# Moving the second gate scaling of both SwiGLU up-projections from the Vector engine to GpSimd

A Trainium2 kernel in raw Bass, reviewed for correctness before it was run.

## The reference

~~~python
import jax, jax.numpy as jnp
from jax import lax
import numpy as np
D_MODEL = 1024
BATCH = 1
SEQ = 512
DEPTH = 1
DEC_BATCH = 8
DEC_SEQ = 4
PAST_LEN = 4096
PAGE_SIZE = 128
ML_HEADS = 4
ML_DK = 128
ML_DV = 128
GLA_HEADS = 4
GLA_DK = 64
GLA_DV = 128
GLA_RANK = 16
GLA_TAU = 16.0
MIX_WIDTH = ML_HEADS * ML_DV + GLA_HEADS * GLA_DV
CHUNK = 64
N_MEM = 256
XA_HEADS = 4
XA_DH = D_MODEL // XA_HEADS
D_FF = 2816
EPS = 1e-6
IN_SIZES = (ML_HEADS * ML_DK, ML_HEADS * ML_DK, ML_HEADS * ML_DV, ML_HEADS, ML_HEADS, ML_HEADS * ML_DV,
            GLA_HEADS * GLA_DK, GLA_HEADS * GLA_DK, GLA_HEADS * GLA_DV, GLA_RANK, GLA_HEADS * GLA_DV)
D_IN = sum(IN_SIZES)
kernel_name = 'hymba_mlstm_gla_macaron_memxattn_step'
def _rmsnorm(x, g):
    xf = x.astype(jnp.float32)
    y = xf * lax.rsqrt(jnp.mean(xf * xf, axis=-1, keepdims=True) + EPS)
    return (y * g.astype(jnp.float32)).astype(x.dtype)
def _head_rmsnorm(h, g):
    hf = h.astype(jnp.float32)
    y = hf * lax.rsqrt(jnp.mean(hf * hf, axis=-1, keepdims=True) + EPS)
    return y * g.astype(jnp.float32).reshape(h.shape[-2:])
def _swiglu(x, wg, wu, wd):
    return (jax.nn.silu(x @ wg) * (x @ wu)) @ wd
def _chunk_len(T):
    return CHUNK if T % CHUNK == 0 else T
def _to_chunks(a, L):
    B, T = a.shape[:2]
    return jnp.moveaxis(a.reshape((B, T // L, L) + a.shape[2:]), 1, 0)
def _from_chunks(a):
    a = jnp.moveaxis(a, 0, 1)
    return a.reshape((a.shape[0], a.shape[1] * a.shape[2]) + a.shape[3:])
def _mlstm(q, k, v, i_pre, logf, C0, n0, m0):
    L = _chunk_len(q.shape[1])
    mask = jnp.tril(jnp.ones((L, L), dtype=bool))[None, :, :, None]
    def step(carry, inp):
        C, n, m = carry
        qc, kc, vc, ic, fc = inp
        b = jnp.cumsum(fc, axis=1)
        a = b + m[:, None, :]
        Dm = jnp.where(mask, b[:, :, None, :] - b[:, None, :, :] + ic[:, None, :, :], -jnp.inf)
        mt = jnp.maximum(a, jnp.max(Dm, axis=2))
        w_inter = jnp.exp(a - mt)
        W = jnp.exp(Dm - mt[:, :, None, :])
        s = jnp.einsum('bthd,bshd->btsh', qc, kc) * W
        num = jnp.einsum('btsh,bshv->bthv', s, vc) + w_inter[..., None] * jnp.einsum('bthd,bhdv->bthv', qc, C)
        den = jnp.sum(s, axis=2) + w_inter * jnp.einsum('bthd,bhd->bth', qc, n)
        h = num / jnp.maximum(jnp.abs(den), jnp.exp(-mt))[..., None]
        wL = W[:, -1]
        iL = w_inter[:, -1]
        C_new = iL[..., None, None] * C + jnp.einsum('bsh,bshd,bshv->bhdv', wL, kc, vc)
        n_new = iL[..., None] * n + jnp.einsum('bsh,bshd->bhd', wL, kc)
        return (C_new, n_new, mt[:, -1]), h
    xs = (_to_chunks(q, L), _to_chunks(k, L), _to_chunks(v, L), _to_chunks(i_pre, L), _to_chunks(logf, L))
    init = (C0.astype(jnp.float32), n0.astype(jnp.float32), m0.astype(jnp.float32))
    (C, n, m), h = lax.scan(step, init, xs)
    return _from_chunks(h), C, n, m
def _gla(q, k, v, loga, S0):
    L = _chunk_len(q.shape[1])
    mask = jnp.tril(jnp.ones((L, L), dtype=bool))[None, :, :, None, None]
    def step(S, inp):
        qc, kc, vc, lc = inp
        Bc = jnp.cumsum(lc, axis=1)
        o_inter = jnp.einsum('bthd,bhdv->bthv', qc * jnp.exp(Bc), S)
        decay = jnp.exp(jnp.where(mask, Bc[:, :, None] - Bc[:, None, :], -jnp.inf))
        A = jnp.einsum('bthd,bshd,btshd->btsh', qc, kc, decay)
        o = o_inter + jnp.einsum('btsh,bshv->bthv', A, vc)
        BL = Bc[:, -1]
        S_new = jnp.exp(BL)[..., None] * S + jnp.einsum('bshd,bshv->bhdv', kc * jnp.exp(BL[:, None] - Bc), vc)
        return S_new, o
    xs = (_to_chunks(q, L), _to_chunks(k, L), _to_chunks(v, L), _to_chunks(loga, L))
    S, o = lax.scan(step, S0.astype(jnp.float32), xs)
    return _from_chunks(o), S
def _layer(x, mem_k, mem_v, C0, n0, m0, S0, w):
    Bsz, T, _ = x.shape
    f32 = jnp.float32
    x = x + 0.5 * _swiglu(_rmsnorm(x, w['ffn1_norm_g']), w['ffn1_w_gate'], w['ffn1_w_up'], w['ffn1_w_down'])
    z = _rmsnorm(x, w['mix_norm_g']) @ w['w_in']
    mq, mk, mv, mi, mf, mo, gq, gk, gv, ga, gg = jnp.split(z, np.cumsum(IN_SIZES)[:-1].tolist(), axis=-1)
    mq = mq.reshape(Bsz, T, ML_HEADS, ML_DK).astype(f32)
    mk = mk.reshape(Bsz, T, ML_HEADS, ML_DK).astype(f32) * (ML_DK ** -0.5)
    mv = mv.reshape(Bsz, T, ML_HEADS, ML_DV).astype(f32)
    i_pre = (mi + w['mlstm_b_i']).astype(f32)
    logf = jax.nn.log_sigmoid((mf + w['mlstm_b_f']).astype(f32))
    h_ml, C, n, m = _mlstm(mq, mk, mv, i_pre, logf, C0, n0, m0)
    y_ml = jax.nn.sigmoid(mo.astype(f32)) * _head_rmsnorm(h_ml, w['mlstm_out_g']).reshape(Bsz, T, ML_HEADS * ML_DV)
    gq = gq.reshape(Bsz, T, GLA_HEADS, GLA_DK).astype(f32) * (GLA_DK ** -0.5)
    gk = gk.reshape(Bsz, T, GLA_HEADS, GLA_DK).astype(f32)
    gv = gv.reshape(Bsz, T, GLA_HEADS, GLA_DV).astype(f32)
    loga = jax.nn.log_sigmoid((ga @ w['gla_w_a2'] + w['gla_b_a']).astype(f32)) / GLA_TAU
    loga = loga.reshape(Bsz, T, GLA_HEADS, GLA_DK)
    h_gla, S = _gla(gq, gk, gv, loga, S0)
    y_gla = jax.nn.silu(gg.astype(f32)) * _head_rmsnorm(h_gla, w['gla_out_g']).reshape(Bsz, T, GLA_HEADS * GLA_DV)
    y_mix = jnp.concatenate([y_ml, y_gla], axis=-1).astype(x.dtype)
    x = x + y_mix @ w['w_out']
    q = (_rmsnorm(x, w['xattn_norm_g']) @ w['xattn_w_q']).reshape(Bsz, T, XA_HEADS, XA_DH)
    s = jnp.einsum('bthd,bmhd->bhtm', q.astype(f32), mem_k.astype(f32)) * (XA_DH ** -0.5)
    p = jax.nn.softmax(s, axis=-1)
    o = jnp.einsum('bhtm,bmhd->bthd', p, mem_v.astype(f32)).reshape(Bsz, T, D_MODEL).astype(x.dtype)
    x = x + o @ w['xattn_w_o']
    x = x + 0.5 * _swiglu(_rmsnorm(x, w['ffn2_norm_g']), w['ffn2_w_gate'], w['ffn2_w_up'], w['ffn2_w_down'])
    return x, C.astype(C0.dtype), n.astype(n0.dtype), m.astype(m0.dtype), S.astype(S0.dtype)
def setup_inputs(seed: int = 0) -> dict:
    key = jax.random.key(seed)
    ks = list(jax.random.split(key, 40))
    ctr = [0]
    def nrm(shape, scale=1.0):
        k = ks[ctr[0]]
        ctr[0] += 1
        return scale * jax.random.normal(k, shape, jnp.float32)
    def gain(n):
        return 1.0 + 0.02 * nrm((DEPTH, n))
    d = {}
    d['x_prompt'] = nrm((BATCH, SEQ, D_MODEL))
    d['x_sample'] = nrm((DEC_BATCH, DEC_SEQ, D_MODEL))
    d['mem_prompt'] = nrm((BATCH, N_MEM, D_MODEL))
    d['cache_mem_k'] = nrm((DEPTH, DEC_BATCH, N_MEM, XA_HEADS, XA_DH))
    d['cache_mem_v'] = nrm((DEPTH, DEC_BATCH, N_MEM, XA_HEADS, XA_DH))
    d['state_mlstm_c'] = nrm((DEPTH, DEC_BATCH, ML_HEADS, ML_DK, ML_DV), 0.3)
    d['state_mlstm_n'] = nrm((DEPTH, DEC_BATCH, ML_HEADS, ML_DK), 0.3)
    d['state_mlstm_m'] = nrm((DEPTH, DEC_BATCH, ML_HEADS))
    d['state_gla_s'] = nrm((DEPTH, DEC_BATCH, GLA_HEADS, GLA_DK, GLA_DV), 0.3)
    d['ffn1_norm_g'] = gain(D_MODEL)
    d['ffn1_w_gate'] = nrm((DEPTH, D_MODEL, D_FF), D_MODEL ** -0.5)
    d['ffn1_w_up'] = nrm((DEPTH, D_MODEL, D_FF), D_MODEL ** -0.5)
    d['ffn1_w_down'] = nrm((DEPTH, D_FF, D_MODEL), D_FF ** -0.5)
    d['mix_norm_g'] = gain(D_MODEL)
    d['w_in'] = nrm((DEPTH, D_MODEL, D_IN), D_MODEL ** -0.5)
    d['mlstm_b_i'] = nrm((DEPTH, ML_HEADS), 0.1)
    d['mlstm_b_f'] = jnp.linspace(3.0, 6.0, ML_HEADS, dtype=jnp.float32)[None, :] + nrm((DEPTH, ML_HEADS), 0.1)
    d['mlstm_out_g'] = gain(ML_HEADS * ML_DV)
    d['gla_w_a2'] = nrm((DEPTH, GLA_RANK, GLA_HEADS * GLA_DK), GLA_RANK ** -0.5)
    d['gla_b_a'] = nrm((DEPTH, GLA_HEADS * GLA_DK), 0.1)
    d['gla_out_g'] = gain(GLA_HEADS * GLA_DV)
    d['w_out'] = nrm((DEPTH, MIX_WIDTH, D_MODEL), MIX_WIDTH ** -0.5)
    d['xattn_norm_g'] = gain(D_MODEL)
    d['mem_norm_g'] = gain(D_MODEL)
    d['xattn_w_q'] = nrm((DEPTH, D_MODEL, D_MODEL), D_MODEL ** -0.5)
    d['xattn_w_k'] = nrm((DEPTH, D_MODEL, D_MODEL), D_MODEL ** -0.5)
    d['xattn_w_v'] = nrm((DEPTH, D_MODEL, D_MODEL), D_MODEL ** -0.5)
    d['xattn_w_o'] = nrm((DEPTH, D_MODEL, D_MODEL), D_MODEL ** -0.5)
    d['ffn2_norm_g'] = gain(D_MODEL)
    d['ffn2_w_gate'] = nrm((DEPTH, D_MODEL, D_FF), D_MODEL ** -0.5)
    d['ffn2_w_up'] = nrm((DEPTH, D_MODEL, D_FF), D_MODEL ** -0.5)
    d['ffn2_w_down'] = nrm((DEPTH, D_FF, D_MODEL), D_FF ** -0.5)
    d['final_norm_g'] = 1.0 + 0.02 * nrm((D_MODEL,))
    return d
def reference(x_prompt, x_sample, mem_prompt, cache_mem_k, cache_mem_v, state_mlstm_c, state_mlstm_n,
              state_mlstm_m, state_gla_s, ffn1_norm_g, ffn1_w_gate, ffn1_w_up, ffn1_w_down, mix_norm_g, w_in,
              mlstm_b_i, mlstm_b_f, mlstm_out_g, gla_w_a2, gla_b_a, gla_out_g, w_out, xattn_norm_g, mem_norm_g,
              xattn_w_q, xattn_w_k, xattn_w_v, xattn_w_o, ffn2_norm_g, ffn2_w_gate, ffn2_w_up, ffn2_w_down,
              final_norm_g):
    layer_w = dict(ffn1_norm_g=ffn1_norm_g, ffn1_w_gate=ffn1_w_gate, ffn1_w_up=ffn1_w_up, ffn1_w_down=ffn1_w_down,
                   mix_norm_g=mix_norm_g, w_in=w_in, mlstm_b_i=mlstm_b_i, mlstm_b_f=mlstm_b_f,
                   mlstm_out_g=mlstm_out_g, gla_w_a2=gla_w_a2, gla_b_a=gla_b_a, gla_out_g=gla_out_g, w_out=w_out,
                   xattn_norm_g=xattn_norm_g, mem_norm_g=mem_norm_g, xattn_w_q=xattn_w_q, xattn_w_k=xattn_w_k,
                   xattn_w_v=xattn_w_v, xattn_w_o=xattn_w_o, ffn2_norm_g=ffn2_norm_g, ffn2_w_gate=ffn2_w_gate,
                   ffn2_w_up=ffn2_w_up, ffn2_w_down=ffn2_w_down)
    Bp = x_prompt.shape[0]
    dt = x_prompt.dtype
    xp, xs = x_prompt, x_sample
    mk_l, mv_l, cp_l, np_l, mp_l, sp_l, cs_l, ns_l, ms_l, ss_l = [], [], [], [], [], [], [], [], [], []
    for l in range(DEPTH):
        w = {name: arr[l] for name, arr in layer_w.items()}
        mem_n = _rmsnorm(mem_prompt, w['mem_norm_g'])
        mem_k_p = (mem_n @ w['xattn_w_k']).reshape(Bp, N_MEM, XA_HEADS, XA_DH)
        mem_v_p = (mem_n @ w['xattn_w_v']).reshape(Bp, N_MEM, XA_HEADS, XA_DH)
        c0 = jnp.zeros((Bp, ML_HEADS, ML_DK, ML_DV), dt)
        n0 = jnp.zeros((Bp, ML_HEADS, ML_DK), dt)
        m0 = jnp.zeros((Bp, ML_HEADS), dt)
        s0 = jnp.zeros((Bp, GLA_HEADS, GLA_DK, GLA_DV), dt)
        xp, c_p, n_p, m_p, s_p = _layer(xp, mem_k_p, mem_v_p, c0, n0, m0, s0, w)
        xs, c_s, n_s, m_s, s_s = _layer(xs, cache_mem_k[l], cache_mem_v[l], state_mlstm_c[l], state_mlstm_n[l],
                                        state_mlstm_m[l], state_gla_s[l], w)
        mk_l.append(mem_k_p)
        mv_l.append(mem_v_p)
        cp_l.append(c_p)
        np_l.append(n_p)
        mp_l.append(m_p)
        sp_l.append(s_p)
        cs_l.append(c_s)
        ns_l.append(n_s)
        ms_l.append(m_s)
        ss_l.append(s_s)
    y_prompt = _rmsnorm(xp, final_norm_g)
    y_sample = _rmsnorm(xs, final_norm_g)
    return (y_prompt, y_sample, jnp.stack(mk_l), jnp.stack(mv_l), jnp.stack(cp_l), jnp.stack(np_l),
            jnp.stack(mp_l), jnp.stack(sp_l), jnp.stack(cs_l), jnp.stack(ns_l), jnp.stack(ms_l), jnp.stack(ss_l))
_drawn_inputs = setup_inputs
def setup_inputs(seed=0):
    import zlib
    import numpy as np
    out = dict(_drawn_inputs(seed))
    spreads = {}
    factors = {'ffn1_norm_g': 3.903,
     'mlstm_b_i': 8.0,
     'mlstm_out_g': 8.0,
     'gla_out_g': 7.518,
     'xattn_norm_g': 8.0,
     'mem_norm_g': 2.911,
     'ffn2_norm_g': 7.805,
     'final_norm_g': 2.747}
    for name, (base, spread) in spreads.items():
        noise = np.random.default_rng([zlib.crc32(name.encode()), seed]).standard_normal(out[name].shape)
        drawn = base * np.exp(spread * noise) if base else spread * noise
        out[name] = __import__('jax').numpy.asarray(drawn.astype(out[name].dtype))
    for name, factor in factors.items():
        out[name] = (out[name] * factor).astype(out[name].dtype)
    return out
~~~

## The kernel before

This version passed the check below.

Parts that the change does not touch are left out, as marked.

~~~python
import concourse.bass as bass
from concourse import mybir
from contextlib import ExitStack
D = 1024
ND = D // 128
TP, B, TS = 512, 8, 4
NS = B * TS
T = TP + NS
HT = T // 2
FF = 2816
NF = FF // 128
H, DK, DV, GK = 4, 128, 128, 64
L = 128
NC = TP // L
MEM = 256
EPS = 1e-6
RANK = 16
LEVELS = 6
TAU = 16.0
Z_GA, Z_GATE, Z_GQ, Z_GK, Z_GV, Z_MQ, Z_MK, Z_MV, Z_MO, Z_GG, NZ = 0, 1, 2, 4, 6, 10, 14, 18, 22, 26, 30
COL_MQ, COL_MI, COL_MF, COL_MO, COL_GQ, COL_GA, COL_GG = 0, 1536, 1540, 1544, 2056, 3080, 3096
C_ID, C_ONE, C_LEVEL, C_CAUSAL = 0, 128, 256, 256 + (LEVELS + 1) * 64
C_RESTART = C_CAUSAL + 128
C_SCAUSAL = C_RESTART + T
C_OWN = C_SCAUSAL + NS
N_CONST = C_OWN + B
G_FFN1, G_MIX, G_XA, G_MEM, G_FFN2, G_FIN, G_ML, G_GLA, G_BA, N_GAIN = 0, 8, 16, 24, 32, 40, 48, 52, 56, 58
LOG_EXP = "natural_log_exp_and_others"
UNIT = 1024
F32, F32R = mybir.dt.float32, mybir.dt.float32r
ALU, ACT, AX = mybir.AluOpType, mybir.ActivationFunctionType, mybir.AxisListType
def build(nc, a, o):
    ctx = ExitStack()
    with ctx:
        sems = {}
        def sem(name):
            if name not in sems:
                sems[name] = ctx.enter_context(nc.semaphore(name))
            return sems[name]
        base = (nc.sbuf_base + 63) // 64 * 64
        AT_X = base
        AT_XN = AT_X + ND * T * 4
        AT_H = AT_XN + 2 * ND * T * 4
        AT_W = AT_H + 2 * NF * T * 4
        AT_MISC = AT_W + 8 * UNIT * 4
        END = AT_MISC + 32000
# ... lines 47 to 54 left out
        xn_lo, _ = at("xn_lo", [128, ND, T], p, F32R)
        h_hi, p = at("h_hi", [128, NF, T], AT_H, F32R)
        h_lo, _ = at("h_lo", [128, NF, T], p, F32R)
        h2_hi, p = at("h2_hi", [128, NF, T], AT_XN, F32R)
        h2_lo, p = at("h2_lo", [128, NF, T], p, F32R)
        xn2_hi, p = at("xn2_hi", [128, ND, T], p, F32R)
        xn2_lo, p = at("xn2_lo", [128, ND, T], p, F32R)
# ... lines 62 to 75 left out
        gains, p = at("gains", [128, N_GAIN], p)
        rinv, p = at("rinv", [128, T], p)
        acc, p = at("acc", [128, T], p)
        sq, sig, hf = [], [], []
        AT_SQ = p
        for n in range(2):
            t_, p = at(f"sq{n}", [128, T], p)
            sq.append(t_)
            t_, p = at(f"sig{n}", [128, T], p)
            sig.append(t_)
# ... lines 86 to 112 left out
        R_U, R_W, R_M, R_WI, R_EM, R_WL, R_B, R_T = range(8)
        E_U, E_B, E_M, E_W, E_T = Z_MV + 1, Z_MV + 2, Z_MV + 3, Z_MO, Z_MO + 1
# ... lines 115 to 193 left out
        K_BUF, V_BUF = (0, 1, 2, 3, 0, 1, 2, 3), (0, 4, 5, 6, 1, 2, 3, 7)
# ... lines 195 to 203 left out
        ps = ctx.enter_context(nc.psum_tensor("ps", [128, 8, 512], F32))
        gg_sig = [sq[0], sig[0], sq[1], sig[1]]
        S_DECAY = 7
        S_DIFF = [9 + 2 * n for n in range(LEVELS + 1)]
        S_QK = [k + 1 for k in S_DIFF]
        S_SCORES = [9] + [k + 2 for k in S_DIFF]
        S_SUM = S_SCORES[-1] + 1
        S_IN, S_OUT, S_ROWS = S_SUM + 1, S_SUM + 2, S_SUM + 3
        S_LOG = 10
        BLOCKS = list(range(Z_MV)) + list(range(Z_MO, NZ)) + list(range(Z_MV, Z_MO))
        TURN = [BLOCKS.index(k) for k in range(NZ)]
# ... lines 215 to 242 left out
        U_UP1, B_UP1 = 0, 1
        U_DN1, B_DN1 = U_UP1 + 2 * NF, B_UP1 + 2 * NF
        B_N2 = B_DN1 + ND
        U_IN, B_IN = U_DN1 + 3 * ND, B_N2 + 1
        assert B_IN % 4 == 2
        U_OUT, B_OUT = U_IN + NZ, B_IN + NZ
        TURNS = ["o0", "o1", "u0", "o2", "u1", "o3", "u2", "m0", "o4", "u3", "o5", "s4", "u4", "m1", "o6", "s5", "u5", "o7"]
        OUT_BUF = [B_OUT + TURNS.index(f"o{d}") for d in range(ND)]
        B_MEM = [B_OUT + TURNS.index(f"m{n}") for n in range(2)]
        B_UPD = [B_OUT + TURNS.index(f"u{n}") for n in range(6)]
        UPD_AT = {1: 0, 2: 1, 3: 2, 4: 3, 5: 4, 6: 5}
        N3_AT = {3: (0,), 5: (1,), 6: (2, 3), 7: (4,), 9: (5,), 13: (6,), 14: (7,)}
        B_N3 = B_OUT + len(TURNS)
        U_KV, B_KV = U_OUT + ND, (B_N3 + 1, B_N3 + 2, B_N3 + 5, B_N3 + 6)
        B_KT = (B_N3 + 3, B_N3 + 4)
        U_XQ, B_XQ = U_KV + 16, B_N3 + 7
        U_XO, B_XO = U_XQ + ND, B_XQ + ND
        B_N4 = B_XO + ND
        U_UP2, B_UP2 = U_XO + ND, B_N4 + 1
        U_DN2, B_DN2 = U_UP2 + 2 * NF, B_UP2 + 2 * NF
        B_N5 = B_DN2 + ND
        U_END = U_DN2 + 3 * ND
        Y_SS = 2 * ((B_DN2 + ND - 1) % 4)
# ... lines 266 to 273 left out
        DN_K = [(0, 8), (8, 15), (15, 22)]
        LAST = [(0, 2 * L), (2 * L, T)]
# ... lines 276 to 279 left out
        def _(sp):
            raw_ready = [sem(f"raw_ready{n}") for n in range(4)]
            lo_done = sem("lo_done")
            sp.dma_start(const[:, 0:C_LEVEL], a["consts"][:, 0:C_LEVEL]).then_inc(sem("const_in"), 16)
            for c in range(NC):
                sp.dma_start(xp_nat[:, c, :], a["x_prompt"][0, c * L:(c + 1) * L, :]).then_inc(sem(f"x_in{c}"), 16)
            def load(slot, src, free):
                if free is not None:
                    sp.wait_ge(lo_done, free)
                kts, cols = src.shape[1], src.shape[2]
                dst = raw[slot][:, 0:kts * cols].rearrange("p (k c) -> p k c", k=kts)
                sp.dma_start(dst, src).then_inc(raw_ready[slot], 16)
            def load_up(n, u0, first=0):
                for k in range(4 * first):
                    load(k, (gate, up)[k % 2][n][:, :, 128 * (k // 2):128 * (k // 2) + 128], None)
                with sp.Fori(0, NF // 2 - first) as i:
                    for k in range(4):
                        w = (gate, up)[k % 2][n]
                        load((u0 + k) % 4, w[:, :, bass.ds(i * 256 + (256 * first + 128 * (k // 2)), 128)],
                             i * 4 + (u0 + 4 * first + k - 3))
            def load_down(n, u0):
                with sp.Fori(0, 2) as i:
                    for k in range(12):
                        lo, hi = DN_K[k % 3]
                        load((u0 + k) % 4, down[n][:, lo:hi, bass.ds(i * 512 + 128 * (k // 3), 128)],
                             i * 12 + (u0 + k - 3))
            def load_blocks(w, u0, bodies, col, step=512):
                with sp.Fori(0, bodies) as i:
                    for k in range(4):
                        load((u0 + k) % 4, w[:, :, bass.ds(i * step + (col + 128 * k), 128)], i * 4 + (u0 + k - 3))
            load_up(0, U_UP1, 1)
            load_down(0, U_DN1)
            load(U_IN % 4, w_in[:, :, COL_GA:COL_GA + 128], U_IN - 3)
            sp.wait_ge(lo_done, U_IN + 1 - 3)
            gate_unit = raw[(U_IN + 1) % 4][:, :].rearrange("p (k c) -> p k c", k=8)
            sp.dma_start(gate_unit[:, :, 0:H], w_in[:, :, COL_MI:COL_MI + H]).then_inc(sem("gate_i_in"), 16)
            sp.wait_ge(sem("gate_i_in"), 16)
            sp.dma_start(gate_unit[:, :, 32:32 + H], w_in[:, :, COL_MF:COL_MF + H])\
              .then_inc(raw_ready[(U_IN + 1) % 4], 16)
            load_blocks(w_in, U_IN + Z_GQ, 2, COL_GQ)
            load_blocks(w_in, U_IN + TURN[Z_MQ], 2, COL_MQ)
            load_blocks(w_in, U_IN + TURN[Z_MO], 2, COL_MO, COL_GG - COL_MO)
            load_blocks(w_in, U_IN + TURN[Z_MV], 1, COL_MQ + 1024)
            load_blocks(w_out, U_OUT, 2, 0)
            for u in range(16):
                w, c, kt = (wk, wv)[u // 8], (u // 4) % 2, 2 * (u % 4)
                load((U_KV + u) % 4, w[:, kt:kt + 2, 512 * c:512 * c + 512], U_KV + u - 3)
            load_blocks(wq, U_XQ, 2, 0)
            load_blocks(wo, U_XO, 2, 0)
            load_up(1, U_UP2)
            load_down(1, U_DN2)
            for c in range(NC):
                sp.wait_ge(sem("y_act"), c + 1)
                sp.wait_ge(sem("y_dve"), c + 1)
                sp.dma_start(o["y_prompt"][0, c * L:(c + 1) * L, :], yf_tok[:, c, :]).then_inc(sem("y_out"), 16)
            sp.wait_ge(sem("y_act"), NC + 1)
            sp.wait_ge(sem("y_dve"), NC + 1)
            sp.dma_start(o["y_sample"].rearrange("b t d -> (b t) d"), yf_s[:, :]).then_inc(sem("y_out"), 16)
            sp.wait_ge(sem("y_out"), 16 * (NC + 1))
        @block.gpsimd
        def _(pool):
            steps = [0]
            def link(ins):
                steps[0] += 1
                ins.then_inc(sem("pool_chain"), 1)
                pool.wait_ge(sem("pool_chain"), steps[0])
            pool.wait_ge(sem("x_in3"), 16)
            pool.dma_start(const[:, C_LEVEL:], a["consts"][:, C_LEVEL:]).then_inc(sem("small_in"), 16)
            pool.dma_start(sel[:, :, :], a["sel"].rearrange("h (k p) -> h k p", k=H)).then_inc(sem("small_in"), 16)
            pool.dma_start(a2w[:, :], a["gla_w_a2"][0]).then_inc(sem("small_in"), 16)
            pool.dma_start(gate_b[0:H, :], a["mlstm_b_i"].rearrange("a h -> h a")).then_inc(sem("small_in"), 16)
            pool.dma_start(gate_b[32:32 + H, :], a["mlstm_b_f"].rearrange("a h -> h a")).then_inc(sem("small_in"), 16)
            pool.dma_start(m0[:, :], a["state_mlstm_m"][0].rearrange("b h -> h b"),
                           allow_slow_non_contiguous=True).then_inc(sem("small_in"), 16)
            pool.wait_ge(sem("evac"), B_IN)
            pool.memset(gla_a[64:128, :, :, 0:64], 0.0).then_inc(sem("zeros_set"), 1)
            pool.wait_ge(sem("zeros_set"), 1)
            pool.wait_ge(sem("norm_inv"), 2)
            pool.memset(lv_acc[:, :, :, :], 0.0).then_inc(sem("zeros_set"), 1)
            c_in = a["state_mlstm_c"][0].rearrange("b h k v -> h k b v")
            s_in = a["state_gla_s"][0].rearrange("b (p r) k v -> p (r k) b v", r=2)
            c_out = o["mlstm_c_s"][0].rearrange("b h k v -> h k b v")
            s_out = o["gla_s_s"][0].rearrange("b (p r) k v -> p (r k) b v", r=2)
            pool.wait_ge(sem("pe_unit"), U_IN + NZ)
            pool.wait_ge(sem("rows_made"), 1)
            for h in range(H):
                pool.dma_start(ring[:, h, :, :], c_in[h]).then_inc(sem("state_in"), 16)
            pool.wait_ge(sem("levels_done"), 1)
            pool.dma_start(s_nrow[:, :], a["state_mlstm_n"][0].rearrange("b h k -> (b h) k"))\
                .then_inc(sem("n_in"), 16)
            for pr in range(2):
                pool.dma_start(gla_ring[:, pr, :, :], s_in[pr]).then_inc(sem("gla_in"), 16)
            pool.memset(s_st[64:128, 0:H:2, :], 0.0).then_inc(sem("zeros_set"), 1)
            pool.wait_ge(sem("zeros_set"), 3)
            pool.memset(s_st[0:64, 1:H:2, :], 0.0).then_inc(sem("zeros_set"), 1)
            pool.wait_ge(sem("zeros_set"), 4)
            pool.memset(s_row0[:, :], 0.0).then_inc(sem("zeros_set"), 1)
            pool.wait_ge(sem("zeros_set"), 5)
            pool.memset(s_row1[:, :], 0.0).then_inc(sem("zeros_set"), 1)
            pool.wait_ge(sem("zeros_set"), 6)
            pool.memset(q_row[:, :, :], 0.0).then_inc(sem("zeros_set"), 1)
            pool.wait_ge(sem("cn_done"), NC)
            pool.wait_ge(sem("gs_done"), NC)
            pool.dma_start(o["mlstm_c_p"][0, 0].rearrange("h k v -> k h v"), cn_st[:, :, 0:DV]).then_inc(sem("st_out"), 16)
            pool.dma_start(o["mlstm_n_p"][0, 0].rearrange("h k -> k h"), cn_st[:, :, DV],
                           allow_slow_non_contiguous=True).then_inc(sem("st_out"), 16)
            pool.dma_start(o["mlstm_m_p"][0, 0].rearrange("(h a) -> h a", a=1), rows[:, R_M, TP - 1:TP])\
                .then_inc(sem("st_out"), 16)
            for h in range(H):
                r = 64 * (h % 2)
                pool.dma_start(o["gla_s_p"][0, 0, h], s_st[r:r + 64, h, :]).then_inc(sem("st_out"), 16)
            pool.dma_start(o["mlstm_m_s"][0].rearrange("b h -> h b"),
                           rows[:, R_M, TP + TS - 1:T:TS], allow_slow_non_contiguous=True)\
                .then_inc(sem("st_out"), 16)
            pool.wait_ge(sem("heads_mm"), 2)
            pool.dma_start(mem_nat[:, :, :], a["mem_prompt"][0].rearrange("(mb p) c -> p mb c", p=128))\
                .then_inc(sem("mem_in"), 16)
            for n in range(6):
                pool.wait_ge(sem("evac"), B_UPD[n] + 1)
                for e in range(2):
                    seqs = slice(4 * (n % 2), 4 * (n % 2) + 4)
                    if n < 4:
                        h = 2 * (n // 2) + e
                        pool.dma_start(c_out[h][:, seqs, :], ring[:, h, seqs, :]).then_inc(sem("state_out"), 16)
                    else:
                        pool.dma_start(s_out[e][:, seqs, :], gla_ring[:, e, seqs, :]).then_inc(sem("state_out"), 16)
                if n == 0:
                    pool.wait_ge(sem("n_new"), 2)
                    pool.dma_start(o["mlstm_n_s"][0].rearrange("b h k -> (b h) k"), s_nrow[:, :]).then_inc(sem("st_out"), 16)
            pool.wait_ge(sem("st_out"), 16 * 9)
            pool.wait_ge(sem("state_out"), 16 * 12)
            pool.sem_inc(sem("mixer_stored"), 1)
            def load_cache(src, b, buf):
                pool.dma_start(kv[buf][:, :, :], src[0, b].rearrange("(mb p) h d -> p mb (h d)", p=128))\
                    .then_inc(sem(f"kv_in{buf}"), 16)
            pool.wait_ge(sem("pe_unit"), U_OUT + ND)
            load_cache(a["cache_mem_k"], 0, K_BUF[0])
            pool.wait_ge(sem("evac"), B_KV[1] + 1)
            pool.dma_start(mem_k_out, mem_k_nat[:, :, :]).then_inc(sem("k_stored"), 16)
            pool.wait_ge(sem("pe_unit"), U_KV + 16)
            for b in (1, 2):
                load_cache(a["cache_mem_k"], b, K_BUF[b])
            pool.wait_ge(sem("evac"), B_KV[3] + 1)
            pool.dma_start(mem_v_out, mem_v_nat[:, :, :]).then_inc(sem("v_stored"), 16)
            pool.wait_ge(sem("mem_kT_mm"), 2)
            pool.wait_ge(sem("k_stored"), 16)
            load_cache(a["cache_mem_k"], 3, K_BUF[3])
            for b in range(4, B):
                pool.wait_ge(sem("kT_mm"), 4 * (b - 3))
                load_cache(a["cache_mem_k"], b, K_BUF[b])
            pool.wait_ge(sem("kT_mm"), 4 * 5)
            load_cache(a["cache_mem_v"], 0, V_BUF[0])
            pool.wait_ge(sem("sc_mm"), NC)
            pool.wait_ge(sem("q_padded"), 1)
            for b in range(1, 4):
                load_cache(a["cache_mem_v"], b, V_BUF[b])
            for b in range(4, 7):
                pool.wait_ge(sem("kT_mm"), 4 * (b + 2))
                load_cache(a["cache_mem_v"], b, V_BUF[b])
            pool.wait_ge(sem("av_mm"), NC)
            pool.wait_ge(sem("v_stored"), 16)
            load_cache(a["cache_mem_v"], 7, V_BUF[7])
        @block.scalar
        def _(act):
            raw_ready = [sem(f"raw_ready{n}") for n in range(4)]
            pe_unit, evac = sem("pe_unit"), sem("evac")
            steps = [0]
            def link(ins):
                steps[0] += 1
                ins.then_inc(sem("act_chain"), 1)
                act.wait_ge(sem("act_chain"), steps[0])
            def split(u0, i=0, per=0):
                act.wait_ge(raw_ready[u0 % 4], 16 * (u0 // 4 + 1) + i * (4 * per))
                if u0 >= 2:
                    act.wait_ge(pe_unit, i * per + (u0 - 1))
                act.activation(w_hi[u0 % 2][:, :], raw[u0 % 4][:, :], ACT.Copy).then_inc(sem("hi_done"), 1)
            def square(r, src, ready, value, i=0, per=0):
                act.wait_ge(ready, value)
                if r >= 2:
                    act.wait_ge(sem("acc_done"), i * per + (r - 1))
                act.activation(sq[r % 2][:, :], src, ACT.Square).then_inc(sem("sq_done"), 1)
            def norm_inverse(g, buf):
                act.preload_act_table_set(LOG_EXP)
                act.wait_ge(sem("norm_mm"), g + 1)
                act.activation(halves(sig[0][:, :]), pair(buf), ACT.Ln, bias=EPS, scale=1.0 / D).then_inc(evac, 1)
                act.wait_ge(evac, buf + 1)
                act.activation(rinv[:, :], sig[0][:, :], ACT.Exp, scale=-0.5).then_inc(sem("norm_inv"), 1)
            def norm_hi(gain, d, ready, value):
                if value:
                    act.wait_ge(ready, value)
                dst = xn2_hi if gain == G_FFN2 else xn_hi
                act.activation(dst[:, d, :], x[:, d, :], ACT.Copy, scale=gains[:, gain + d:gain + d + 1])\
                   .then_inc(sem("xnh_done"), 1)
            act.dma_start(xs_nat[:, :], a["x_sample"].rearrange("b t d -> (b t) d")).then_inc(sem("xs_in"), 16)
            rows_of = [("ffn1_norm_g", G_FFN1, 8), ("mix_norm_g", G_MIX, 8), ("xattn_norm_g", G_XA, 8),
                       ("ffn2_norm_g", G_FFN2, 8), ("final_norm_g", G_FIN, 8),
                       ("mem_norm_g", G_MEM, 8), ("mlstm_out_g", G_ML, 4), ("gla_out_g", G_GLA, 4), ("gla_b_a", G_BA, 2)]
            for name, g, n in rows_of:
                src = a[name] if name == "final_norm_g" else a[name][0]
                act.dma_start(gain_rows[g:g + n, :], src.rearrange("(n p) -> n p", p=128))\
                    .then_inc(sem("gains_in"), 16)
            act.preload_act_table_set(LOG_EXP)
            def x_square(c):
                n = L if c < NC else NS
                src = xp_nat[:, c, :] if c < NC else xs_nat[:, :]
                link(act.activation(x_junk[0:n, :], src, ACT.Square, accum_out=x_ss[0:n, c:c + 1]))
            for c in range(NC):
                act.wait_ge(sem("xT_mm"), c + 1)
                act.activation(x[:, 0:4, c * L:(c + 1) * L], ps[:, 2 * c, :].rearrange("p (d t) -> p d t", d=4), ACT.Copy)\
                   .then_inc(sem("x_act"), 1)
                if c < 2:
                    x_square(c)
            split(0)
            act.wait_ge(sem("x_act"), NC)
            act.wait_ge(sem("xs_made"), 1)
            for d in range(5):
                norm_hi(G_FFN1, d, sem("x_dve"), 0 if d < 4 else NC)
            split(1)
            for d in range(5, ND):
                norm_hi(G_FFN1, d, sem("x_dve"), NC)
            for c in range(2, NC + 1):
                x_square(c)
            split(2)
            norm_inverse(0, B_N1)
            def ffn_up(n, u0, b0):
                def turn(i, k, f0, split_it=True):
                    j = k // 2
                    if split_it:
                        split(u0 + 2 * f0 + k + 2, i, 4)
                    act.wait_ge(evac, i * 4 + (b0 + 2 * f0 + k + 1))
                    if k % 2 == 0:
                        act.activation(sig[j][:, :], sq[j][:, :], ACT.Sigmoid).then_inc(sem("sig_done"), 1)
                    else:
                        fb = bass.ds(i * 2 + (f0 + j), 1) if not isinstance(i, int) else slice(f0 + j, f0 + j + 1)
# ... lines 514 to 517 left out
                if n == 0:
                    for k in range(4):
                        turn(0, k, 0, k > 0)
                    f0 = 2
                with act.Fori(0, (NF - f0) // 2) as i:
                    for k in range(4):
                        turn(i, k, f0)
# ... lines 525 to 713 left out
            kv_evac(3)
            with act.Fori(0, 2) as i:
                for k in range(4):
                    split(U_XQ + k + 2, i, 4)
# ... lines 718 to 777 left out
            def last_square(half):
                lo, hi = LAST[half]
                act.wait_ge(evac if half else sem("x_half"), B_DN2 + ND if half else 1)
                if half == 0:
                    act.wait_ge(sem("acc_done"), 30)
                act.activation(sq[1][:, lo:hi], x[:, ND - 1, lo:hi], ACT.Square).then_inc(sem("sq_done"), 1)
            def final_factor(half):
                cc = (slice(0, 2), slice(2, NC + 1))[half]
# ... lines 786 to 791 left out
                n, dst, q = final_rows(c)
                act.wait_ge(sem("yT_mm"), c + 1)
                act.activation(dst[0:n, 0:512], ps[0:n, q, :], ACT.Copy, scale=y_r[0:n, 1, c:c + 1])\
                   .then_inc(sem("y_act"), 1)
            last_square(0)
            final_factor(0)
            first_half(0)
            last_square(1)
            first_half(1)
            final_factor(1)
            for c in range(2, NC + 1):
                first_half(c)
        @block.vector
        def _(dve):
            pe_unit, evac = sem("pe_unit"), sem("evac")
            steps = [0]
            def link(ins):
                steps[0] += 1
                ins.then_inc(sem("dve_chain"), 1)
                dve.wait_ge(sem("dve_chain"), steps[0])
            def split(u0, i=0, per=0):
                dve.wait_ge(sem("hi_done"), i * per + (u0 + 1))
                dve.tensor_tensor(w_lo[u0 % 2][:, :], raw[u0 % 4][:, :], w_hi[u0 % 2][:, :].bitcast(F32),
                                  ALU.subtract).then_inc(sem("lo_done"), 1)
            def add_square(r):
                dve.wait_ge(sem("sq_done"), r + 1)
                if r % ND == 0:
                    dve.wait_ge(sem("norm_inv"), r // ND + 1)
                    dve.tensor_copy(acc[:, :], sq[r % 2][:, :]).then_inc(sem("acc_done"), 1)
                else:
                    dve.wait_ge(sem("acc_done"), r)
                    dve.tensor_tensor(acc[:, :], acc[:, :], sq[r % 2][:, :], ALU.add).then_inc(sem("acc_done"), 1)
            def norm_lo(g, gain, d):
                hi, lo = (xn2_hi, xn2_lo) if gain == G_FFN2 else (xn_hi, xn_lo)
                dve.wait_ge(sem("xnh_done"), 8 * g + d + 1)
                dve.scalar_tensor_tensor(out=lo[:, d, :], in0=x[:, d, :], scalar=gains[:, gain + d:gain + d + 1],
                                         in1=hi[:, d, :].bitcast(F32), op0=ALU.mult, op1=ALU.subtract)\
                   .then_inc(sem("xnl_done"), 1)
            link(dve.memset(acc[:, TP:T], 0.0))
            for c in range(NC):
                if c == 3:
                    dve.wait_ge(sem("gain_mm"), 1)
                    dve.tensor_copy(gains[:, :], ps[:, 0, 256:256 + N_GAIN])
                    dve.tensor_copy(x[:, :, TP:T], ps[:, 0, 0:ND * NS].rearrange("p (d t) -> p d t", d=ND))\
                       .then_inc(sem("xs_made"), 1)
                dve.wait_ge(sem("xT_mm"), c + 1)
                dve.tensor_copy(x[:, 4:8, c * L:(c + 1) * L], ps[:, 2 * c + 1, :].rearrange("p (d t) -> p d t", d=4))\
                   .then_inc(sem("x_dve"), 1)
            split(0)
            for d in range(5):
                norm_lo(0, G_FFN1, d)
            split(1)
            for d in range(5, ND):
                norm_lo(0, G_FFN1, d)
            for c in range(NC + 1):
                n = L if c < NC else NS
                dve.wait_ge(sem("act_chain"), c + 1)
                dve.tensor_scalar(acc[0:n, c * L:c * L + n], ident[0:n, 0:n], x_ss[0:n, c:c + 1], None, ALU.mult)\
                   .then_inc(sem("ss_diag"), 1)
            split(2)
            dve.wait_ge(sem("norm_inv"), 1)
            def ffn_up(n, u0, b0):
                def turn(i, k, f0, split_it=True):
                    j, p0 = k // 2, NF * n + f0
                    u, b = u0 + 2 * f0, b0 + 2 * f0
                    dve.wait_ge(pe_unit, i * 4 + (u + k + 1))
                    if k % 2 == 0:
                        dve.tensor_tensor(halves(sq[j][:, :]), pair(b0 + k), halves(rinv[:, :]), ALU.mult)\
                           .then_inc(evac, 1)
                        if split_it:
                            split(u + k + 2, i, 4)
                        dve.wait_ge(sem("sig_done"), i * 2 + (p0 + j + 1))
                        dve.tensor_tensor(sq[j][:, :], sq[j][:, :], rinv[:, :], ALU.mult)\
                           .then_inc(sem("gate_scaled"), 1)
                        dve.wait_ge(sem("gate_scaled"), i * 2 + (p0 + j + 1))
                        dve.tensor_tensor(sig[j][:, :], sq[j][:, :], sig[j][:, :], ALU.mult)\
                           .then_inc(sem("gate_done"), 1)
                    else:
                        dve.wait_ge(sem("gate_done"), i * 2 + (p0 + j + 1))
                        dve.tensor_tensor(halves(hf[j][:, :]), pair(b0 + k), halves(sig[j][:, :]), ALU.mult)\
                           .then_inc(evac, 1)
                        split(u + k + 2, i, 4)
                        dve.wait_ge(sem("hh_done"), i * 2 + (p0 + j + 1))
                        fb = slice(f0 + j, f0 + j + 1) if isinstance(i, int) else bass.ds(i * 2 + (f0 + j), 1)
                        dve.tensor_tensor((h_lo, h2_lo)[n][:, fb, :].rearrange("p a t -> p (a t)"), hf[j][:, :],
                                          (h_hi, h2_hi)[n][:, fb, :].bitcast(F32).rearrange("p a t -> p (a t)"),
                                          ALU.subtract).then_inc(sem("hl_done"), 1)
                f0 = 0
                if n == 0:
                    for k in range(4):
                        turn(0, k, 0, k > 0)
                    f0 = 2
                with dve.Fori(0, (NF - f0) // 2) as i:
                    for k in range(4):
                        turn(i, k, f0)
            def add_block(d, buf, scale):
                dve.scalar_tensor_tensor(out=halves(x[:, d, :].rearrange("p a t -> p (a t)")), in0=pair(buf),
                                         scalar=scale, in1=halves(x[:, d, :].rearrange("p a t -> p (a t)")),
                                         op0=ALU.mult, op1=ALU.add).then_inc(evac, 1)
            def block_lo(d, r0, g, gain):
                if gain is not None:
                    norm_lo(g, gain, d)
                add_square(r0 + d)
            def ffn_down(u0, b0, r0, g, gain):
                for k in range(24):
                    if k % 3 == 2:
                        d = k // 3
                        dve.wait_ge(pe_unit, u0 + k + 1)
                        add_block(slice(d, d + 1), b0 + d, 0.5)
                        if k == 23 and gain is not None:
                            split(u0 + k + 2)
                        block_lo(d, r0, g, gain)
                    if k < (23 if gain is not None else 22):
                        split(u0 + k + 2)
            def residual(u0, bufs, r0, g, gain, beside):
                for k in range(ND):
                    dve.wait_ge(pe_unit, u0 + k + 1)
                    add_block(slice(k, k + 1), bufs[k], 1.0)
                    if k == ND - 1:
                        split(u0 + k + 2)
                    block_lo(k, r0, g, gain)
                    if k < ND - 1:
                        split(u0 + k + 2)
                    beside(k)
            def beside_w_out(k):
                if k in (3, 5):
                    n = (k - 3) // 2
                    q = 2 * (B_MEM[n] % 4)
                    for d in range(4):
                        m = 4 * n + d
                        dve.wait_ge(sem("mem_hi_done"), m - m % 2 + 2)
                        ins = dve.scalar_tensor_tensor(out=mem_lo[:, m, :], in0=ps[:, q + d // 2, MEM * (d % 2):MEM * (d % 2) + MEM],
                                                       scalar=gains[:, G_MEM + m:G_MEM + m + 1],
                                                       in1=mem_hi[:, m, :].bitcast(F32), op0=ALU.mult, op1=ALU.subtract)
                    ins.then_inc(evac, 1)
            ffn_up(0, U_UP1, B_UP1)
            ffn_down(U_DN1, B_DN1, 0, 1, G_MIX)
            dve.wait_ge(sem("norm_inv"), 2)
            def row(r, lo=0, hi=T):
                return rows[:, r, lo:hi]
            def by_chunk(r):
                return rows[:, r, 0:TP].rearrange("p (c t) -> p c t", c=NC)
            def by_seq(r):
                return rows[:, r, TP:T].rearrange("p (b t) -> p b t", b=B)
            def make_decay():
# ... lines 937 to 1054 left out
            for k in range(NZ):
                dve.wait_ge(pe_unit, U_IN + k + 1)
                dve.tensor_tensor(halves(z[:, BLOCKS[k], :]), pair(B_IN + k if k < Z_GV else k % 2), halves(rinv[:, :]),
                                  ALU.mult).then_inc(evac, 1)
                if k + 1 < NZ:
# ... lines 1060 to 1180 left out
            def chunk_lo(c):
                dve.wait_ge(sem("ym_hi"), c + 1)
                dve.tensor_tensor(y_lo[:, :, c * L:(c + 1) * L], y_raw[:, :, :],
                                  y_hi[:, :, c * L:(c + 1) * L].bitcast(F32), ALU.subtract).then_inc(sem("ym_lo"), 1)
            il_s = rinv[:, 0:H * B].rearrange("p (h b) -> p h b", h=H)
            def sample_rows():
                dve.wait_ge(sem("zeros_set"), 6)
# ... lines 1188 to 1311 left out
            for k in range(ND):
                dve.wait_ge(pe_unit, U_XQ + k + 1)
                dve.tensor_tensor(halves(xq[:, k, :]), pair(B_XQ + k), halves(rinv[:, :]), ALU.mult).then_inc(evac, 1)
                split(U_XQ + k + 2)
                if k == 1:
# ... lines 1317 to 1426 left out
            def last_square(half):
                lo, hi = LAST[half]
                dve.wait_ge(sem("sq_done"), 32 + half)
                dve.wait_ge(sem("acc_done"), 31 + half)
                dve.tensor_tensor(acc[:, lo:hi], acc[:, lo:hi], sq[1][:, lo:hi], ALU.add).then_inc(sem("acc_done"), 1)
            def second_half(c):
                n, q = L if c < NC else NS, y_set(c)
# ... lines 1434 to 1448 left out
        def _(pe):
# ... lines 1450 to 1494 left out
            LAG, NORM_AT = 5, 6
            XN_MADE = (sem("xnh_done"), sem("xnl_done"))
# ... lines 1497 to 1516 left out
            def blocks(u0, b0, bodies, hi, lo, made=None, base_=0, g=None):
                if made is not None:
# ... lines 1519 to 1521 left out
                    bodies, u0, b0 = bodies - 1, u0 + 4, b0 + 4
                with pe.Fori(0, bodies) as i:
                    for k in range(4):
                        step(u0 + k, b0 + k, hi, lo, i)
            def ffn_down(n, u0, b0, but_last=False):
                def body(i, ks):
                    for k in ks:
# ... lines 1529 to 1532 left out
                        if k < 3:
                            pe.wait_ge(sem("hl_done"), NF * n + hi)
                        unit(u0 + k, b0 + k // 3, (h_hi, h2_hi)[n], (h_lo, h2_lo)[n], lo, hi - lo, k % 3 == 0, k % 3 == 2)
                if but_last:
                    body(0, range(12))
                    body(1, range(9))
                else:
                    with pe.Fori(0, 2) as i:
                        body(i, range(12))
            blocks(U_UP1, B_UP1, NF // 2, xn_hi, xn_lo, XN_MADE, 0, 0)
            ffn_down(0, U_DN1, B_DN1)
            first_two(U_IN, B_IN, xn_hi, xn_lo, XN_MADE, 8, 1)
# ... lines 1545 to 1925 left out
            blocks(U_XO + 4, B_XO + 4, 1, xn_hi, xn_lo)
            blocks(U_UP2, B_UP2, NF // 2, xn2_hi, xn2_lo, XN_MADE, 24, 3)
            def final_transposes(c, blocks_):
                n = L if c < NC else NS
# ... lines 1930 to 1984 left out
_INS = ["x_prompt", "x_sample", "mem_prompt", "cache_mem_k", "cache_mem_v", "state_mlstm_c", "state_mlstm_n",
# ... lines 1986 to 1989 left out
_OUTS = [("y_prompt", (1, TP, D)), ("y_sample", (B, TS, D)), ("mem_k", (1, 1, MEM, H, D // H)),
# ... lines 1991 to 2016 left out
def kernel(**inputs):
    import numpy as _np
    import concourse.bacc as _bacc
    from concourse import mybir as _mybir
    from concourse.bass_utils import run_bass_kernel_spmd as _run
    nc = _bacc.Bacc("TRN2", target_bir_lowering=False, num_devices=1)
    given = {name: _np.ascontiguousarray(inputs[name]) for name in _INS}
    given["consts"], given["sel"] = _constants(_np)
    arrays, a, o = {}, {}, {}
    for name, value in given.items():
        arrays[f"in_{name}"] = value
        a[name] = nc.dram_tensor(f"in_{name}", value.shape, _mybir.dt.from_np(value.dtype), kind="ExternalInput").ap()
    for name, shape in _OUTS:
        o[name] = nc.dram_tensor(f"out_{name}", shape, _mybir.dt.float32, kind="ExternalOutput").ap()
# ... lines 2031 to 2034 left out
~~~

## The change

In each SwiGLU block the gate is multiplied by `rinv` twice: once on leaving PSUM, and once after the sigmoid has read it, so that the up product needs no factor of its own. The second multiply uses only SBUF operands, so it is moved to GpSimd, which has little to do during the up-projections. A small loop `scale_gates(n)` waits for each sigmoid, scales `sq[j]` in place and raises `gate_scaled`. The Vector engine keeps only its wait on that semaphore before it forms gate times sigmoid, which shortens its stream by one pass per feed-forward block.

~~~diff
--- before.py
+++ after.py
@@ -350,8 +350,15 @@
             pool.dma_start(gate_b[0:H, :], a["mlstm_b_i"].rearrange("a h -> h a")).then_inc(sem("small_in"), 16)
             pool.dma_start(gate_b[32:32 + H, :], a["mlstm_b_f"].rearrange("a h -> h a")).then_inc(sem("small_in"), 16)
             pool.dma_start(m0[:, :], a["state_mlstm_m"][0].rearrange("b h -> h b"),
                            allow_slow_non_contiguous=True).then_inc(sem("small_in"), 16)
+            def scale_gates(n):
+                with pool.Fori(0, NF // 2) as i:
+                    for j in range(2):
+                        pool.wait_ge(sem("sig_done"), i * 2 + (NF * n + j + 1))
+                        pool.tensor_tensor(sq[j][:, :], sq[j][:, :], rinv[:, :], ALU.mult)\
+                            .then_inc(sem("gate_scaled"), 1)
+            scale_gates(0)
             pool.wait_ge(sem("evac"), B_IN)
             pool.memset(gla_a[64:128, :, :, 0:64], 0.0).then_inc(sem("zeros_set"), 1)
             pool.wait_ge(sem("zeros_set"), 1)
             pool.wait_ge(sem("norm_inv"), 2)
@@ -438,8 +445,9 @@
                 load_cache(a["cache_mem_v"], b, V_BUF[b])
             pool.wait_ge(sem("av_mm"), NC)
             pool.wait_ge(sem("v_stored"), 16)
             load_cache(a["cache_mem_v"], 7, V_BUF[7])
+            scale_gates(1)
         @block.scalar
         def _(act):
             raw_ready = [sem(f"raw_ready{n}") for n in range(4)]
             pe_unit, evac = sem("pe_unit"), sem("evac")
@@ -859,11 +867,8 @@
                         dve.tensor_tensor(halves(sq[j][:, :]), pair(b0 + k), halves(rinv[:, :]), ALU.mult)\
                            .then_inc(evac, 1)
                         if split_it:
                             split(u + k + 2, i, 4)
-                        dve.wait_ge(sem("sig_done"), i * 2 + (p0 + j + 1))
-                        dve.tensor_tensor(sq[j][:, :], sq[j][:, :], rinv[:, :], ALU.mult)\
-                           .then_inc(sem("gate_scaled"), 1)
                         dve.wait_ge(sem("gate_scaled"), i * 2 + (p0 + j + 1))
                         dve.tensor_tensor(sig[j][:, :], sq[j][:, :], sig[j][:, :], ALU.mult)\
                            .then_inc(sem("gate_done"), 1)
                     else:
~~~

## The check

The check is the build for the chip, then a run in the instruction-level simulator with its race detector on. The run must end, and the outputs must be finite and agree with the reference within bounds. The ways it can end:

A. it passes
B. a data race: two accesses to the same memory (SBUF, PSUM or DRAM) that nothing orders, a PSUM bank conflict among them
C. a semaphore race: a wait that different increments can meet, or an increment or clear that is not ordered with a wait and can change what the wait sees
D. deadlock or hang: instructions wait on each other for ever, whether the build finds the cycle, the simulator stops, or the run times out
E. NaN or inf turns up in an output or on the way
F. wrong values: finite, but they differ from the reference by more than the check allows
G. a read of memory that was never written or still holds another tile's data, or an access out of bounds
H. the build refuses the kernel: no space, an operand or instruction that the hardware rules do not allow, or a check of the builder such as low-precision accumulation
I. the chip stops the program with an error

## The review, before the run

**Trip counts.** The Vector engine's `turn` waits for `gate_scaled` at `i * 2 + (p0 + j + 1)`, with `p0 = NF * n + f0`.
- For n = 0, the peeled turns wait for 1 and 2. The loop with `f0 = 2` runs 10 trips and waits for 3 to 22.
- For n = 1, 11 trips wait for 23 to 44.
- GpSimd runs `Fori(0, NF // 2)`, which is 11 trips of 2, once per layer. It waits for `sig_done` at 1 to 22 and then 23 to 44, and raises `gate_scaled` once each time.

The removed Vector increment was also 44 in total, so no increment is doubled or missing. The peeled first pair needs no peeling on GpSimd, because the values are continuous.

**`sq[j]`.** For block t the order is as follows.
- The Vector engine writes it from PSUM and raises `evac`.
- ScalarE waits for `evac`, reads it in the sigmoid and raises `sig_done`.
- GpSimd waits for `sig_done`, rewrites it and raises `gate_scaled`.
- The Vector engine waits for `gate_scaled` and reads it.

The next write of the same buffer comes later in the Vector stream than that wait. Later users in the down-projection (`square` into `sq[r % 2]`) were already ordered after the Vector read, so they also follow the GpSimd write.

**`sig[j]`.** The Vector engine no longer waits for `sig_done` directly. It reads the sigmoid through `sig_done`, GpSimd, then `gate_scaled`. The `gate_scaled` increment sits on the GpSimd instruction that waited, so the sigmoid has finished. The in-place write of `sig[j]` keeps its `gate_done` wait.

**`rinv`.** GpSimd has no `norm_inv` wait of its own here. The Vector engine waits for `norm_inv` at 1 before `ffn_up(0, ...)`, then evacuates, and GpSimd is downstream of that evacuation. In the second layer the Vector evacuation reads the same `rinv` and must already be ordered after its writer, so the same chain covers GpSimd. The next writer is `norm_inverse`, behind `norm_mm`, which needs squares of x accumulated by the Vector engine after its last `gate_scaled` wait.

**Semaphore races.** Could the increment for t + 1 arrive while the wait for t is open? `sig_done` t + 1 needs the gate evacuation of block t + 1. The Vector engine issues that only after passing `gate_scaled` t, so the chain is strictly serial. The same argument covers the new GpSimd wait on `sig_done`. The `NF * n` base excludes other increments between the layers.

**GpSimd program order.** This is the place that deserves the least trust, because a blocked queue would stall the whole feed-forward.
- `scale_gates(0)` follows the early small loads, whose only wait is `x_in3`. The next wait, `evac` at `B_IN`, lies after the first down-projection, so the loop delays nothing.
- `scale_gates(1)` follows the last cache load, behind `av_mm` and `v_stored`. Attention needs that load before the second feed-forward, and none of the waits before it depends on `ffn_up(1, ...)`. There is no cycle.

**Operands.** `sq` and `rinv` are `[128, T]` tiles with T = 544, allocated with the default dtype that the Vector form used, and all are in SBUF. The Trainium skill's GPSIMD Engine Reference forbids PSUM to this engine but describes `tensor_tensor` on it, with each core handling its own 16 partitions. The in-place multiply maps each element to itself, and no core reads another core's partitions.

**Shared port.** By the Trainium skill's SBUF page, two-input Vector instructions and GpSimd reads contend for a shared interface. The loser waits, so this costs time and does not affect correctness.

**Numerics.** It is the same fp32 product in the same order, so the double-factor algebra is unchanged. No unwritten bytes are read.

**Remaining doubt.** The GpSimd loop with a register-valued wait is new to this engine's block, though the same form runs on the other four engines.

Chances: A 93%, B 2%, C 1%, D 1%, E 0.5%, F 0.5%, G 0.5%, H 1%, I 0.5%.

Forecast: A.

## The result

The version passed the check. It also gave the right result on a Trainium2 chip.

## Which parts matter

Each of these was run through the same check:

- the change without its part at lines 442 to 442 (from `@block.scalar`) of the kernel before: deadlocked ("DeadlockException: Deadlock detected! / simulate(): machine quiescent with 6 timeline(s) still parked — deadlock: /   core 0 I-10040: parked on SemWait { wait: SyncWait { sync_type: semaphore, id: 96, ant_name: Some("barrier_Pool_Activation_PE_DVE_SP_gather"), wait_mode: sem_ge_imm, wait_value: Some(4), wait_reg: None }, receive_overhead_ns: 8 }")
- the change without its part at lines 863 to 865 (from `dve.wait_ge(sem("sig_done"), i * 2 + (p0 + j + 1))`) of the kernel before: failed with a data race ("RaceCondition: Single-core race (core 0) / READ(sq0_71) without proper synchronization with prior op WRITE(sq0_71) which is DVE instruction #25, but this READ is only synchronized with DVE instructions through #24. / Prior Instruction I-2020 : DVE TensorTensor wait:S[sig_done]>=1 out=[dt.float32@sq0_71_set:[[544, 128], [1, 544]]] in=[dt.float32@sq0_71_set:[[544, 128], [1, 544]], dt.float32@rinv_69_set:[[544, 128], [1, 544]]] op=AluOpType.mult  update:S[gate_scaled]++1")

## Why

The check and the chip run decide that it holds. Two runs with a part left out show that both the second call and the Vector deletion are needed.

**Counts.** `scale_gates(n)` makes `NF // 2` = 11 trips of two. It waits for `sig_done` at 1 to 22 for n = 0 and 23 to 44 for n = 1, and raises `gate_scaled` once per wait.

The Vector engine's remaining wait, `i * 2 + (p0 + j + 1)`, covers the same values. For n = 0 the peeled turns wait for 1 and 2, and ten trips with `f0 = 2` wait for 3 to 22. For n = 1 the waits are 23 to 44.

With `scale_gates(1)` left out, `gate_scaled` stops at 22. The first wait of the second `ffn_up`, for 23, then has nothing to meet it. That run deadlocked with six timelines parked. The printed one is parked on a barrier semaphore; the Vector wait is not printed, but the count explains the stall.

**One owner of the scaling.** With the three Vector lines kept, both engines scale `sq[j]` after the same `sig_done` value. The run reported a race on `sq0` against the Vector multiply with `wait:S[sig_done]>=1`. By the formula that is the first turn: i = 0, p0 = 0, j = 0.

The message does not name the reading instruction. The GpSimd multiply fits: `sig_done` orders it after the Vector evacuation, but not after the Vector multiply. That version would also raise `gate_scaled` twice per block and could apply `rinv` twice; the run stopped at the race, so neither was seen.

**`sq[j]` and `sig[j]`.**
- The Vector evacuation writes `sq[j]` and raises `evac`.
- ScalarE waits on `evac`, runs `ACT.Sigmoid` from `sq[j]` into `sig[j]` and raises `sig_done`.
- GpSimd waits on that, rewrites `sq[j]` and raises `gate_scaled` on the multiply itself.
- The Vector engine waits on `gate_scaled` before reading both buffers.

Dropping the direct Vector wait on `sig_done` is sound because GpSimd's multiply comes after that wait. Had GpSimd not waited on `sig_done`, it could have rewritten `sq[j]` under the sigmoid, and the Vector read of `sig[j]` would have lost its order too (not run).

**No run-ahead.** Sigmoid t + 1 needs the evacuation of gate block t + 1. In Vector program order that evacuation follows the `gate_scaled` wait for block t. Neither semaphore therefore gets ahead of an open wait.

**`rinv`.** GpSimd has no `norm_inv` wait in the loop. In the first layer `dve.wait_ge(sem("norm_inv"), 1)` precedes the evacuation that feeds the chain. The corresponding lines before the second layer are not printed; the passing race detector covers them.

**Place in the GpSimd stream.** `scale_gates(0)` stands before `pool.wait_ge(sem("evac"), B_IN)`. The up and down evacuations account for 52 of the increments needed to reach `B_IN`. Placed after that wait, the loop would be held by `evac`, while the Vector engine, at its first `gate_scaled` wait, would be held by the loop (not run).

`scale_gates(1)` stands after the last `load_cache`. Moved ahead of the cache loads, it would wait for `sig_done` of the second feed-forward while withholding data that attention needs first (not run).

**Numerics.** The product, its operands and its place in the formula are unchanged. Both operands are SBUF tiles of T = 544 columns, and the multiply is in place.

**Not settled.** No run left out `scale_gates(0)` or moved either call. No time is shown, so whether the kernel became faster is open.

## On a chip

The chip gave the right result, so correctness there rests on that run. The speed is open: the Trainium skill's GPSIMD Engine Reference puts a two-input elementwise operation at about twice the Vector engine's time, and its SBUF page says two-input Vector operations contend with GpSimd reads for a shared port; no timing is shown.

## The review in hindsight

The forecast of A was right. The deciding steps were the trip count and the ownership chain for `sq[j]`: "It waits for `sig_done` at 1 to 22 and then 23 to 44, and raises `gate_scaled` once each time", and "no increment is doubled or missing". The two runs with a part left out break exactly these: one leaves 22 increments missing and deadlocks, the other gives the scaling two owners and races.

The review also put its least trust in the GpSimd program order, which is where a small slip would stall the kernel, and closed it by placing each call against the waits around it.

One part stays an inference: for the second layer it says `rinv` "must already be ordered after its writer". It rests on the Vector code that was already there, and the passing race detector bears it out. No real flaw is seen.

## What to carry to other kernels

When a step moves to another engine, count its semaphore increments over every call and loop, peeled turns included, against the waits that remain. Leaving out one call here starved a later wait and deadlocked. Delete the old copy together with its increment, because two engines rewriting one buffer behind the same wait, with nothing else to order them, are a data race. Then place the new loop in its engine's program order, and check that no wait in front of it depends on what the loop itself must release.
